# A change to a kernel

A Trainium2 kernel in raw Bass. Each change is traced through the code before it is run; then its result is given, and at the end why.

## The inputs

From the reference program:

~~~python
D_MODEL = 1024
BATCH = 1
SEQ = 256
DEPTH = 2
CHUNK = 64
N_MIXERS = 2
N_CONV_LAYERS = (DEPTH + 1) // 2
N_MLA_LAYERS = DEPTH // 2
D_FF = 2816
FFN_RES_WEIGHT = 0.5
CONV_WIDTH = 31
N_HEADS = 8
QK_NOPE = 128
QK_ROPE = 64
V_HEAD = 128
Q_LORA = 512
KV_LORA = 256
ROPE_THETA = 10000.0
Q_BLOCK = 128
RMS_EPS = 1e-6
POS_OFFSET_MAX = 65536
DEPTH_2 = 1
GRID_W = 64
CTX_LEN = 256
HG_HEADS = 4
HG_DK = 128
HG_DV = 128
HG_KEY = HG_HEADS * HG_DK
HG_VAL = HG_HEADS * HG_DV
HG_CHUNK = 64
ATT_HEADS = 8
ATT_KV_HEADS = 2
ATT_HEAD_DIM = 64
ATT_GROUPS = ATT_HEADS // ATT_KV_HEADS
ATT_Q = ATT_HEADS * ATT_HEAD_DIM
ATT_KV = ATT_KV_HEADS * ATT_HEAD_DIM
ROPE_AXIS_DIM = ATT_HEAD_DIM // 2
N_EXPERTS = 16
EC_CAPACITY_FACTOR = 2
EXPERT_FF = 1024
IN_SPLITS = (HG_KEY, HG_KEY, HG_KEY, HG_VAL, HG_VAL, ATT_Q, ATT_KV, ATT_KV, D_MODEL, D_MODEL)
IN_COLS = 3 * HG_KEY + 2 * HG_VAL + ATT_Q + 2 * ATT_KV + 2 * D_MODEL
N_MOD = 6
NORM_EPS = 1e-6
_drawn_inputs = setup_inputs
def setup_inputs(seed=0):
    out = dict(first_inputs(seed))
    for name, value in second_inputs(seed + 1).items():
        if name != "x":
            out[name + "_2"] = value
    return out
def setup_inputs(seed=0):
    import zlib
    import numpy as np
    out = dict(_drawn_inputs(seed))
    spreads = {}
    factors = {'ffn_norm1': 4.048,
     'mix_norm': 3.57,
     'ffn_norm2': 4.658,
     'conv_norm': 3.602,
     'mla_q_norm': 8.0,
     'mla_kv_norm': 8.0,
     'ctx_2': 4.542,
     'b_mod_2': 3.941,
     'norm2_g_2': 3.02,
     'hg_norm_g_2': 4.694,
     'q_norm_g_2': 8.0,
     'k_norm_g_2': 8.0}
    for name, (base, spread) in spreads.items():
        noise = np.random.default_rng([zlib.crc32(name.encode()), seed]).standard_normal(out[name].shape)
        drawn = base * np.exp(spread * noise) if base else spread * noise
        out[name] = __import__('jax').numpy.asarray(drawn.astype(out[name].dtype))
    for name, factor in factors.items():
        out[name] = (out[name] * factor).astype(out[name].dtype)
    return out
~~~

## The kernel

This version passes the check below. Parts that the changes do not touch are left out, as marked.

~~~python
from contextlib import ExitStack
import numpy as np
# ... lines 3 to 8 stand in the diff
ALU = mybir.AluOpType
ACT = mybir.ActivationFunctionType
AX_X = mybir.AxisListType.X
P = 128
D = 1024
KD = D // P
T = 256
TT = T // P
FF = 2816
EPS = 1e-6
SLOTS = 6
SLOT = 2048
FF_CHUNK = 256
FF_STEPS = FF // FF_CHUNK
CONV_W = 31
# ... lines 24 to 28 left out
N_MOD = 6
HG_HEADS = 4
ATT_HEADS, ATT_HD, ATT_KV = 8, 64, 2
ATT_SCALE = ATT_HD ** -0.5
EXPERTS, CAP, EFF = 16, 32, 1024
# ... lines 34 to 46 stand in the diff
ROWS_B = {"c_2": 0, "c_ctx_2": 8, "b_mod_2": 16, "norm1_g_2": 64, "norm2_g_2": 72, "hg_lb_logits_2": 80,
          "hg_norm_g_2": 96, "final_norm_g_2": 100}
N_ROWS_B = 108
CONST = {}
def constant_table():
# ... lines 52 to 81 left out
    at = 0
# ... lines 83 to 98 left out
def build(nc, x, positions, ffn_norm1, ffn1_w1, ffn1_w3, ffn1_w2, mix_norm, ffn_norm2, ffn2_w1, ffn2_w3, ffn2_w2,
# ... lines 100 to 111 left out
    with ExitStack() as ctx:
        def sb(name, shape, dt=F32):
            return ctx.enter_context(nc.sbuf_tensor(name, shape, dt))
        sems = {}
        def sem(name):
            if name not in sems:
                sems[name] = ctx.enter_context(nc.semaphore(name))
            return sems[name]
        ps = ctx.enter_context(nc.psum_tensor("banks", [P, 8, 512], F32))
        def banks(first, n):
            return ps[:, first:first + n, :].rearrange("p b c -> p (b c)")
        ring = sb("ring", [P, SLOTS, SLOT])
        h = sb("h", [P, KD, T])
        xn = sb("xn", [P, KD, 2 * T])
        squares = sb("squares", [P, KD, 2 * T])
# ... lines 127 to 131 left out
        vec_b = sb("vec_b", [P, N_ROWS_B])
        qk_gain = sb("qk_gain", [P, 2])
        w_dw = sb("w_dw", [P, KD, CONV_W])
        mod = sb("mod", [P, N_MOD * KD, 2])
        gain_mod = sb("gain_mod", [P, 3, KD])
        tok = sb("tok", [P, TT, D])
        silu_gate = sb("silu_gate", [P, 2, 512])
        hidden = sb("hidden", [P, 2, 2, T])
# ... lines 140 to 142 left out
        zero_w = sb("zero_w", [P, 512], BF16)
        eps_col = sb("eps_col", [P, 1])
        lb_tmp = sb("lb_tmp", [P, 3, 2, HG_HEADS])
        floor = sb("floor", [P, 2, 2, HG_HEADS])
# ... lines 147 to 153 stand in the diff
        ident, ones = const("ident"), const("ones")
        class Region:
            def __init__(self):
                self.at = 0
            def take(self, *shape, rows=P):
                n = int(np.prod(shape))
                view = arena[0:rows, self.at:self.at + n]
                self.at += n
                assert self.at <= ARENA, self.at
                names = [f"d{i}" for i in range(len(shape))]
                if len(shape) > 1:
                    sizes = dict(zip(names, shape))
                    view = view.rearrange(f"p ({' '.join(names)}) -> p {' '.join(names)}", **sizes)
# ... lines 167 to 177 stand in the diff
        rope_in, rope_a, rope_b = r2.take(5, T), r2.take(5, T), r2.take(5, T)
        v_tok, o_mla = r2.take(TT, MLA_HEADS, VH), r2.take(MLA_HEADS, T)
        mla_p, mla_pt = r2.take(2, 384), r2.take(2, 3, P)
        cos_t, sin_t, ang, turns, pos_f = (r2.take(T) for _ in range(5))
        r3 = Region()
        hg_q = r3.take(HG_HEADS, T)
# ... lines 184 to 215 left out
        half_g, half_u, half_y, gate_act = r4.take(512), r4.take(512), r4.take(512), r4.take(512)
        gate_sum, up_sum, hid_e, y_e = r4.take(512), r4.take(512), r4.take(512), r4.take(512)
        hid_t = r4.take(KD, CAP)
        aff, aff_e = r4.take(TT, EXPERTS), r4.take(TT, EXPERTS)
        aff_t, work_a, work_b, chosen, slot_t = (r4.take(T) for _ in range(5))
# ... lines 221 to 236 stand in the diff
                ("aq", 10), ("aq", 11), ("ak", 12), ("av", 12)] + [("ga", 13 + i) for i in range(4)] + \
               [("gb", 17 + i) for i in range(4)]
# ... lines 239 to 242 left out
        def _(sp):
            def load(n, src, view, more=0):
                wait_free(sp, n, more)
                sp.dma_start(view, src).then_inc(slot_full[n % SLOTS], 16)
            def cols(n, w, first, width, k_tiles):
                load(n, w.rearrange("(k p) c -> p k c", p=P)[:, :, first:first + width],
# ... lines 249 to 259 stand in the diff
                def up(n, w, c, more):
                    wait_free(sp, n, more)
                    src = w.rearrange("(k p) (s c) -> s p k c", p=P, c=FF_CHUNK)[bass.ds(c, 1)]
                    sp.dma_start(slot(n).rearrange("p (k c) -> p k c", k=KD),
                                 src.rearrange("o p k c -> p (o k) c")).then_inc(slot_full[n % SLOTS], 16)
                def down(n, c, more):
                    wait_free(sp, n, more)
                    src = w2.rearrange("(s k p) c -> s p k c", p=P, k=2)[bass.ds(c, 1)]
                    sp.dma_start(slot(n).rearrange("p (k c) -> p k c", k=2),
                                 src.rearrange("o p k c -> p (o k) c")).then_inc(slot_full[n % SLOTS], 16)
                up(n0, w1, 0, 0)
                up(n0 + 1, w3, 0, 0)
                with sp.Fori(0, FF_STEPS // 2) as i:
                    for j in range(2):
                        n = n0 + 2 + 3 * j
                        up(n, w1, 2 * i + (1 + j), 6 * i)
                        up(n + 1, w3, 2 * i + (1 + j), 6 * i)
                        down(n + 2, 2 * i + j, 6 * i)
                down(n0 + 32, FF_STEPS - 1, 0)
# ... lines 279 to 284 stand in the diff
            ffn(2)
            for j in range(4):
                cols(FIRST["mla_a"] + j, mla_w_a[0], 256 * j, 256 if j < 3 else ROPE, KD)
            for j in range(4):
                cols(FIRST["uq"] + j, mla_w_uq[0].rearrange("c h d -> c (h d)"), 384 * j, 384, 4)
# ... lines 290 to 302 left out
            with sp.Fori(0, EXPERTS) as e:
                for m, w in enumerate((w_exp_gate_2, w_exp_up_2, w_exp_down_2)):
                    for j in range(4):
                        n = FIRST["experts"] + 4 * m + j
                        wait_free(sp, n, 12 * e)
                        src = w[0].rearrange("e (j k p) c -> j e p k c", p=P, k=2)[j][bass.ds(e, 1)]
                        sp.dma_start(slot(n).rearrange("p (k c) -> p k c", k=2),
                                     src.rearrange("o p k c -> p (o k) c")).then_inc(slot_full[n % SLOTS], 16)
            for t in range(TT):
                sp.wait_ge(sem("rows_out"), 2 * t + 2)
                sp.dma_start(out[0].rearrange("(t p) d -> t p d", p=P)[t], tok[:, t, :]).then_inc(sem("stored"), 16)
            sp.wait_ge(sem("stored"), 16 * TT)
        @block.tensor
# ... lines 316 to 322 stand in the diff
                for t in range(TT):
                    last = pe.transpose(ps[:, 2 + k // 2, (k % 2) * T + t * P:(k % 2) * T + t * P + P],
                                        tok[:, t, k * P:k * P + P], ident)
            last.then_inc(sem("x_turned"), 1)
            pe.wait_ge(sem("rows_in"), 16 * (len(ROWS_A) + len(ROWS_B) + 1))
            pe.transpose(ps[:, 0, 0:N_ROWS_A], rows_a, ident[0:N_ROWS_A, 0:N_ROWS_A])
            pe.transpose(ps[:, 1, 0:N_ROWS_B], rows_b, ident[0:N_ROWS_B, 0:N_ROWS_B])
            for k in range(KD):
# ... lines 331 to 336 stand in the diff
                    last = mm(ps[:, 7, 2 * (4 * c + b):2 * (4 * c + b) + 2], mod_rows[:, c % 2, P * b:P * b + P],
                              const("cond_sel"), start=True, stop=True)
                last.then_inc(sem("mod_turned"), 1)
            pe.wait_ge(sem("cond_ready"), 1)
            for c in range(12):
                if c >= 2:
                    pe.wait_ge(sem("mod_copied"), c - 1)
                for half in range(2):
# ... lines 345 to 426 stand in the diff
            pe.wait_ge(sem("xn_ready"), 6)
            for j in range(4):
                n = FIRST["mla_a"] + j
# ... lines 430 to 441 left out
            pe.wait_ge(sem("xn_ready"), 8)
# ... lines 443 to 518 left out
            pe.wait_ge(sem("h_updated"), 6)
# ... lines 520 to 638 left out
            def att_values(u):
# ... lines 640 to 642 left out
                pair = hd // 2
# ... lines 644 to 718 left out
            with pe.Fori(0, EXPERTS) as e:
# ... lines 720 to 741 left out
                for d in range(KD):
                    half = d // 4
# ... lines 744 to 748 left out
            pe.wait_ge(sem("xn_ready"), 14)
# ... lines 750 to 755 left out
        def _(act):
            fn = act.activation
            for rows, table, inputs in ((rows_a, ROWS_A, vectors_a), (rows_b, ROWS_B, vectors_b)):
                for name, first in table.items():
                    src = as_rows(inputs[name])
                    act.dma_start(rows[first:first + src.shape[0], :], src).then_inc(sem("rows_in"), 16)
# ... lines 762 to 770 left out
            fn(h[:, :, :].rearrange("p k t -> p (k t)"), banks(2, 4), ACT.Copy).then_inc(sem("h_loaded"), 1)
            act.dma_start(tok[:, :, :], ctx_2[0].rearrange("(t p) d -> p t d", p=P)).then_inc(sem("ctx_in"), 16)
            act.wait_ge(sem("vectors_ready"), 1)
            fn(cond_pad[:, :, 0:2], vec_b[:, 0:2 * KD].rearrange("p (c k) -> p k c", c=2), ACT.Silu
# ... lines 775 to 785 stand in the diff
            def root(m, bank, dim, region=0, n=T):
                act.wait_ge(sem("sumsq_ready"), m)
                fn(std[:, region:region + n], ps[:, bank, 0:n], ACT.Ln, bias=eps_col[:, 0:1],
                   scale=1.0 / dim).then_inc(sem("log_ready"), 1)
                act.wait_ge(sem("log_ready"), m)
# ... lines 791 to 828 stand in the diff
            root(6, 4, D)
            act.wait_ge(sem("angles_ready"), 1)
            fn(sin_t, ang, ACT.Sin).then_inc(sem("trig_ready"), 1)
            fn(cos_t, turns, ACT.Sin).then_inc(sem("trig_ready"), 1)
            wait_done(act, FIRST["mla_a"] + 1)
            square(banks(0, 2).rearrange("p (k t) -> p k t", t=T), 0, T)
            wait_done(act, FIRST["mla_a"] + 2)
            square(banks(2, 1).rearrange("p (k t) -> p k t", t=T), 4, T)
            wait_done(act, FIRST["mla_a"] + 3)
# ... lines 838 to 840 left out
            for j in range(4):
                b = 5 if j % 2 == 0 else 0
                wait_done(act, FIRST["uq"] + j)
                fn(q_nope[:, 2 * j:2 * j + 2, :].rearrange("p a t -> p (a t)"), ps[:, b, :], ACT.Copy)
                fn(rope_in[:, j, :], ps[:, b + 1, 0:T], ACT.Copy).then_inc(sem("uq_taken"), 1)
# ... lines 846 to 858 left out
            def mla_copy(hd):
# ... lines 860 to 862 left out
                fn(mla_pt[:, hd % 2, :, :].rearrange("p b q -> p (b q)"), ps[:, 2 + hd % 2, 0:3 * P], ACT.Copy
                   ).then_inc(sem("mla_pt"), 1)
            for i in range(MLA_HEADS + 1):
                if i < MLA_HEADS:
# ... lines 867 to 873 stand in the diff
            root(10, 4, D)
            act.wait_ge(sem("ctx_turned"), 1)
            square(banks(0, 4).rearrange("p (k t) -> p k t", t=T), 0, T)
            root(11, 5, D, region=T)
            act.wait_ge(sem("xn_ready"), 10)
            square(h[:, :, :], 0, T)
            root(12, 6, D)
            for m, c, half in ((11, 1, 0), (12, 0, 1)):
                act.wait_ge(sem("xn_ready"), m)
# ... lines 883 to 934 left out
            fn(key_dec_t.rearrange("p d s c -> p (d s c)"), banks(0, 4), ACT.Copy).then_inc(sem("key_dec_t_ready"), 1)
            act.wait_ge(sem("state_product"), 1)
            fn(state0.rearrange("p d h v -> p (d h v)"), banks(4, 2), ACT.Copy).then_inc(sem("state_ready"), 1)
# ... lines 938 to 942 left out
            fn(o_sq.rearrange("p a t -> p (a t)"), banks(0, 2), ACT.Square).then_inc(sem("hg_sq_ready"), 1)
            act.wait_ge(sem("hg_sumsq"), 1)
            o_flat = o_hg.rearrange("p a t -> p (a t)")
            fn(o_flat, banks(2, 2), ACT.Ln, bias=eps_col[:, 0:1], scale=1.0 / P).then_inc(sem("hg_log"), 1)
# ... lines 947 to 949 left out
            fn(att_rinv, banks(4, 4), ACT.Ln, bias=eps_col[:, 0:1], scale=1.0 / ATT_HD).then_inc(sem("att_log"), 1)
# ... lines 951 to 971 left out
            fn(o_att.rearrange("p a t -> p (a t)"), banks(4, 2), ACT.Copy).then_inc(sem("o_att_ready"), 1)
            act.wait_ge(sem("h_updated"), 7)
            square(h[:, :, :], 0, T)
            root(13, 0, D)
            act.wait_ge(sem("xn_ready"), 13)
# ... lines 977 to 982 left out
            fn(tok[:, :, :].rearrange("p t d -> p (t d)"), banks(4, 4), ACT.Copy).then_inc(sem("rows_copied"), 1)
            for k in range(KD):
                act.wait_ge(sem("x_exp_product"), k + 1)
                fn(x_exp[:, k, :], ps[:, 4 + k % 4, :], ACT.Copy).then_inc(sem("x_exp_taken"), 1)
            act.wait_ge(sem("spread_taken"), EXPERTS // 2)
            act.wait_ge(sem("x_exp_taken"), KD)
            with act.Fori(0, EXPERTS) as e:
                n = FIRST["experts"]
                wait_done(act, n - 5, 12 * e)
                fn(x_cur[:, 0], x_exp[:, :, bass.ds(e * CAP, CAP)], ACT.Copy).then_inc(sem("x_cur_ready"), 1)
                wait_done(act, n + 3, 12 * e)
                fn(half_g[0:64, :], ps[64:128, 4, :], ACT.Copy).then_inc(sem("half_g_ready"), 1)
                act.wait_ge(sem("gate_sum_ready"), e + 1)
                fn(gate_act[0:64, :], gate_sum[0:64, :], ACT.Silu).then_inc(sem("gate_act_ready"), 1)
                wait_done(act, n + 7, 12 * e)
                fn(half_u[0:64, :], ps[64:128, 5, :], ACT.Copy).then_inc(sem("half_u_ready"), 1)
# ... lines 999 to 1002 left out
                fn(hid_t.rearrange("p (h c) s -> p h c s", h=2),
                   ps[:, 7, 0:256].rearrange("p (c h s) -> p h c s", c=4, h=2), ACT.Copy).then_inc(sem("hid_t_ready"), 1)
                wait_done(act, n + 11, 12 * e)
                fn(half_y[0:64, :], ps[64:128, 6, :], ACT.Copy).then_inc(sem("half_y_ready"), 1)
            act.wait_ge(sem("h_updated"), 8)
            square(h[:, :, :], 0, T)
            root(14, 4, D)
            for t in range(TT):
                for c in range(2):
                    act.wait_ge(sem("out_turned"), 2 * t + c + 1)
                    fn(tok[:, t, 512 * c:512 * c + 512], ps[:, 2 * t + c, :], ACT.Copy).then_inc(sem("rows_out"), 1)
        @block.vector
        def _(dve):
            steps = [0]
            def step(ins):
                ins.then_inc(sem("dve_step"), 1)
                steps[0] += 1
            def settle():
                dve.wait_ge(sem("dve_step"), steps[0])
            x_in = xn[:, :, T:2 * T]
            dve.memset(cond_pad, 0.0).then_inc(sem("pad_cleared"), 1)
# ... lines 1024 to 1028 left out
            dve.tensor_copy(w_dw[:, :, :].rearrange("p k w -> p (k w)"), ps[:, 6, 0:KD * CONV_W]
                            ).then_inc(sem("vectors_ready"), 1)
# ... lines 1031 to 1039 left out
            dve.tensor_tensor(b, lg[:, 1], m, ALU.subtract).then_inc(sem("floor_logits"), 1)
            dve.wait_ge(sem("floor_exp"), 1)
            step(dve.tensor_tensor(m, a, b, ALU.add))
            settle()
            step(dve.reciprocal(m, m))
            settle()
# ... lines 1046 to 1103 stand in the diff
                            step(dve.tensor_scalar(conv_acc[:, j, :], u, w_dw[:, j, 0:1], None, ALU.mult))
                            tap_done[j] = steps[0]
                        else:
                            dve.wait_ge(sem("dve_step"), tap_done[j])
                            ins = dve.scalar_tensor_tensor(conv_acc[:, j, :], u, w_dw[:, j, w:w + 1],
                                                           conv_acc[:, j, :], ALU.mult, ALU.add)
                            if w < CONV_W - 1:
                                step(ins)
# ... lines 1112 to 1121 stand in the diff
            step(dve.tensor_copy(pos_f, pos_i[:, :]))
            settle()
            step(dve.tensor_scalar(ang, pos_f, const("inv_freq"), None, ALU.mult))
            settle()
            step(dve.tensor_scalar(turns, ang, 1.0 / TWO_PI, ROUND_MAGIC, ALU.mult, ALU.add))
# ... lines 1127 to 1138 left out
            dve.wait_ge(sem("h_updated"), 4)
# ... lines 1140 to 1153 left out
            dve.tensor_tensor(rope_a, rope_a, rope_b, ALU.add).then_inc(sem("rope_ready"), 1)
# ... lines 1155 to 1174 left out
            for i in range(MLA_HEADS + 2):
# ... lines 1176 to 1178 left out
                    mla_norm(i)
                if i >= 2:
# ... lines 1181 to 1186 stand in the diff
            normed(11, xn[:, :, 0:T], banks(0, 4).rearrange("p (k t) -> p k t", t=T), gain_mod[:, 1, :], region=T)
            dve.wait_ge(sem("xn_ready"), 10)
            normed(12, x_in, h[:, :, :], gain_mod[:, 0, :])
# ... lines 1190 to 1267 left out
            dve.tensor_tensor(key_dec[:, 0], pre_c[:, 0, :, T:T + 1].to_broadcast([P, HG_HEADS, T]), pre_c[:, 0, :, 1:T + 1],
                              ALU.subtract).then_inc(sem("end_ready"), 1)
# ... lines 1270 to 1306 left out
            dve.tensor_tensor(att_kr[:, :, T:2 * T], rot[:, 4:6, :], sq[:, 4:6, :], ALU.add).then_inc(sem("att_ready"), 1)
# ... lines 1308 to 1329 left out
            dve.tensor_tensor(merged, merged, gate_b, ALU.add).then_inc(sem("merged_ready"), 1)
# ... lines 1331 to 1334 left out
            last.then_inc(sem("h_updated"), 1)
            dve.wait_ge(sem("h_updated"), 7)
# ... lines 1337 to 1353 left out
            src, other = aff_t, (work_a, work_b)
            for i in range(CAP // 8):
# ... lines 1356 to 1360 left out
                src = dst
# ... lines 1362 to 1384 left out
            with dve.Fori(0, EXPERTS) as e:
# ... lines 1386 to 1389 left out
                dve.tensor_tensor(up_sum[0:64, :], ps[0:64, 5, :], half_u[0:64, :], ALU.add).then_inc(sem("up_sum_ready"), 1)
# ... lines 1391 to 1394 left out
                dve.tensor_tensor(y_e[0:64, :], ps[0:64, 6, :], half_y[0:64, :], ALU.add).then_inc(sem("y_ready"), 1)
# ... lines 1396 to 1399 left out
            last.then_inc(sem("h_updated"), 1)
            dve.wait_ge(sem("h_updated"), 8)
# ... lines 1402 to 1421 left out
~~~

## The check

Each version is built for the chip and then run in the instruction-level simulator with its race detector on. The run must end, and the outputs must be finite and agree with the reference within bounds. A version can fail by a data race, a semaphore race, a deadlock, NaN or inf, wrong values, a read of memory that it has not written, or a refusal by the build. The simulator fills memory that was never written with NaN and refuses most reads of bytes that still belong to an earlier tile. The race detector takes semaphore waits and drains, with what follows from them, as order. Queue order serves between TensorE's matmuls and transposes, except in the row-tile case below; on another engine it does not order a compute instruction's write after an earlier compute instruction's read, whatever the distance. It also counts as data races, when nothing orders them, two engines on one PSUM bank and 32-partition quadrant, reads included; two matmuls from different row tiles of one tiling mode into one bank and quadrant; and two Pool instructions in which different Q7 cores both read or both write the same 16 partitions, the cores being counted from each operand's start partition. A wait on an engine's compute instruction covers its earlier compute instructions. Most reads of SBUF or PSUM bytes last written under another tensor's name are refused, padding included.

## Change 1, to the kernel above

~~~diff
--- before.py
+++ after.py
@@ -3,6 +3,7 @@
 import concourse.bass as bass
 from concourse import mybir
 F32 = mybir.dt.float32
+F32R = mybir.dt.float32r
 I32 = mybir.dt.int32
 U8 = mybir.dt.uint8
 BF16 = mybir.dt.bfloat16
@@ -34,13 +35,22 @@
 LEVELS = [64, 32, 16, 8, 4, 2, 1]
 ROUND_WIDE, ROUND_DIAG = len(LEVELS), len(LEVELS) + 1
 ROUNDS = len(LEVELS) + 2
-STREAM = [("mod", 24), ("ffn0", 33), ("pw1", 8), ("pw2", 4), ("ffn1", 33), ("ffn2", 33), ("mla_a", 4), ("uq", 4),
+STREAM = [("ffn0", 33), ("pw1", 8), ("mod", 24), ("pw2", 4), ("ffn1", 33), ("ffn2", 33), ("mla_a", 4), ("uq", 4),
           ("ukv", 2), ("mla_o", 4), ("ffn3", 33), ("w_in", 21), ("branch", 4), ("w_out", 4), ("experts", 12 * EXPERTS)]
 FIRST = {}
 _at = 0
 for _name, _n in STREAM:
     FIRST[_name] = _at
     _at += _n
+SPLIT = ("ffn0", "pw1", "pw2", "ffn1", "ffn2", "ffn3")
+HALF_BUFS = 4
+HALF = {}
+for _name, _n in STREAM:
+    if _name in SPLIT:
+        for _s in range(_n):
+            HALF[FIRST[_name] + _s] = 2 * len(HALF)
+X_SPLITS = {name: i for i, name in enumerate(SPLIT)}
+XN_HALF = {m: i + 1 for i, m in enumerate((1, 2, 3, 4, 5, 9))}
 ROWS_A = {"ffn_norm1": 0, "mix_norm": 16, "ffn_norm2": 32, "conv_norm": 48, "mla_q_norm": 56, "mla_kv_norm": 60,
           "final_norm": 62}
 N_ROWS_A = 70
@@ -147,7 +157,14 @@
         mla_stat = sb("mla_stat", [P, 4, MLA_HEADS, TT])
         att_stat = sb("att_stat", [P, 4, ATT_HEADS * TT])
         ARENA = 22100
+        arena_at = -(-nc.sbuf_base // 32) * 32
         arena = sb("arena", [P, ARENA])
+        LOW = (ARENA - HALF_BUFS * SLOT - 2 * KD * T - 8 * T) // 8 * 8
+        def split_tensor(name, shape, first):
+            return nc.alloc_sbuf_tensor_at(name, shape, F32R, offset=arena_at + 4 * first)
+        w_split = split_tensor("w_split", [P, HALF_BUFS, 2, SLOT // 2], LOW)
+        x_split = split_tensor("x_split", [P, 2, KD, T], LOW + HALF_BUFS * SLOT)
+        hid_split = split_tensor("hid_split", [P, 2, 2, 2, T], LOW + HALF_BUFS * SLOT + 2 * KD * T)
         def const(name, rows=P):
             a, b = CONST[name]
             return consts[0:rows, a:b]
@@ -167,11 +184,12 @@
                 return view
         r0 = Region()
         rows_a, rows_b, rows_dw = r0.take(P, rows=N_ROWS_A), r0.take(P, rows=N_ROWS_B), r0.take(D, rows=CONV_W)
-        cond_pad, mod_rows = r0.take(KD, 32), r0.take(2, 512)
         mask_in = r0.take(len(LEVELS) + 1, P).bitcast(I32)
         r1 = Region()
         PAD = CONV_W - 1
         conv_in, conv_acc, glu_sig = r1.take(KD, PAD + T), r1.take(KD, T), r1.take(2, 2 * T)
+        cond_pad, mod_rows = r1.take(KD, 32), r1.take(2, 512)
+        assert max(r0.at, r1.at) <= LOW
         r2 = Region()
         latent, latent_n = r2.take(6, T), r2.take(6, T)
         q_nope, k_nope = r2.take(MLA_HEADS, T), r2.take(MLA_HEADS, T)
@@ -221,16 +239,26 @@
         slot_tok = r4.take(TT, EXPERTS)
         top8 = r4.take(8)
         slot_full = [sem(f"slot_full_{i}") for i in range(SLOTS)]
-        slot_done = sem("slot_done")
+        slot_free = sem("slot_free")
+        half_done = sem("half_done")
         def wait_free(sp, n, more=0):
             if n >= SLOTS:
-                sp.wait_ge(slot_done, n - SLOTS + 1 + more)
+                sp.wait_ge(slot_free, n - SLOTS + 1 + more)
         def wait_full(pe, n, more=0):
             pe.wait_ge(slot_full[n % SLOTS], 16 * (n // SLOTS + 1) + more)
         def wait_done(eng, n, more=0):
-            eng.wait_ge(slot_done, n + 1 + more)
+            if n in HALF:
+                eng.wait_ge(half_done, HALF[n] + 2 + more)
+            else:
+                eng.wait_ge(slot_free, n + 1 + more)
         def slot(n):
             return ring[:, n % SLOTS, :]
+        def half_slot(n, o, columns):
+            if columns:
+                return slot(n).rearrange("p (k c) -> p k c", k=KD)[:, :, o * P:o * P + P]
+            return slot(n)[:, o * D:o * D + D].rearrange("p (k c) -> p k c", k=KD)
+        def half_part(n, o, part):
+            return w_split[:, (HALF[n] + o) % HALF_BUFS, part, :].rearrange("p (k c) -> p k c", k=KD)
         w_ffn = [(ffn1_w1[0], ffn1_w3[0], ffn1_w2[0]), (ffn2_w1[0], ffn2_w3[0], ffn2_w2[0]),
                  (ffn1_w1[1], ffn1_w3[1], ffn1_w2[1]), (ffn2_w1[1], ffn2_w3[1], ffn2_w2[1])]
         PROJ = [("q", 0), ("q", 1), ("ff", 2), ("ff", 3), ("fb", 4), ("fb", 5), ("i", 6), ("i", 7), ("g", 8), ("g", 9),
@@ -249,11 +277,6 @@
                      slot(n)[:, 0:k_tiles * width].rearrange("p (k c) -> p k c", k=k_tiles))
             sp.dma_start(consts[:, :], constants).then_inc(sem("consts_in"), 16)
             sp.dma_start(tok[:, :, :], x[0].rearrange("(t p) d -> p t d", p=P)).then_inc(sem("x_in"), 16)
-            for c in range(12):
-                for half in range(2):
-                    n = FIRST["mod"] + 2 * c + half
-                    load(n, w_mod_2[0].rearrange("(k p) c -> p k c", p=P)[:, 4 * half:4 * half + 4, 512 * c:512 * c + 512],
-                         slot(n).rearrange("p (k c) -> p k c", k=4))
             def ffn(f):
                 n0 = FIRST[f"ffn{f}"]
                 w1, w3, w2 = w_ffn[f]
@@ -279,6 +302,11 @@
             ffn(0)
             for j in range(KD):
                 cols(FIRST["pw1"] + j, conv_w_pw1[0], D * (j % 2) + 256 * (j // 2), 256, KD)
+            for c in range(12):
+                for half in range(2):
+                    n = FIRST["mod"] + 2 * c + half
+                    load(n, w_mod_2[0].rearrange("(k p) c -> p k c", p=P)[:, 4 * half:4 * half + 4, 512 * c:512 * c + 512],
+                         slot(n).rearrange("p (k c) -> p k c", k=4))
             for j in range(4):
                 cols(FIRST["pw2"] + j, conv_w_pw2[0], 256 * j, 256, KD)
             ffn(1)
@@ -316,7 +344,19 @@
         def _(pe):
             mm = pe.matmul
             def done(ins):
-                ins.then_inc(slot_done, 1)
+                ins.then_inc(slot_free, 1)
+            def wait_split(n, o, more_slots=0):
+                if o == 0:
+                    pe.wait_ge(sem("half_split"), HALF[n] // 2 + 1 + more_slots)
+                else:
+                    pe.wait_ge(slot_free, n + 1 + more_slots)
+            def mm3(out_, n, o, k, moving, start, stop, **kw):
+                hi, lo = half_part(n, o, 0)[:, k, :], half_part(n, o, 1)[:, k, :]
+                mm(out_, hi, moving(0), start=start, stop=False, **kw)
+                mm(out_, hi, moving(1), start=False, stop=False, **kw)
+                return mm(out_, lo, moving(0), start=False, stop=stop, **kw)
+            def wait_x(name):
+                pe.wait_ge(sem("x_split_ready"), 2 * X_SPLITS[name] + 2)
             pe.wait_ge(sem("consts_in"), 16)
             pe.wait_ge(sem("x_in"), 16)
             for k in range(KD):
@@ -331,6 +371,74 @@
                 last = pe.transpose(ps[:, 6, k * CONV_W:(k + 1) * CONV_W], rows_dw[:, k * P:k * P + P],
                                     ident[0:CONV_W, 0:CONV_W])
             last.then_inc(sem("rows_turned"), 1)
+            def sum_squares(m, k_tiles, n, bank, first=0):
+                pe.wait_ge(sem("squares_ready"), m)
+                for k in range(k_tiles):
+                    last = mm(ps[:, bank, 0:n], ones[:, 0:P], squares[:, first + k, 0:n],
+                              start=(k == 0), stop=(k == k_tiles - 1))
+                last.then_inc(sem("sumsq_ready"), 1)
+            x_in = xn[:, :, T:2 * T]
+            def ffn(f, norm):
+                n0 = FIRST[f"ffn{f}"]
+                steps = FF_STEPS * f
+                sum_squares(norm, KD, T, 4)
+                for b in range(4):
+                    mm(banks(b, 1), zero_w[:, 0:P], zero_w[:, :], start=True, stop=False, skip_group_check=True)
+                def up(n, bank, more):
+                    for o in range(2):
+                        wait_split(n, o, more)
+                        for k in range(KD):
+                            last = mm3(ps[:, bank, o * T:o * T + T], n, o, k, lambda part: x_split[:, part, k, :],
+                                       start=(k == 0), stop=(k == KD - 1))
+                        last.then_inc(half_done, 1)
+                def down(n, c, more_slot, more):
+                    pe.wait_ge(sem("hid_split_ready"), steps + c + 1 + more)
+                    for o in range(2):
+                        wait_split(n, o, more_slot)
+                        for d in range(KD):
+                            last = mm3(ps[:, d // 2, (d % 2) * T:(d % 2) * T + T], n, o, d,
+                                       lambda part: hid_split[:, c % 2, part, o, :],
+                                       start=False, stop=False, skip_group_check=True)
+                        last.then_inc(half_done, 1)
+                wait_x(f"ffn{f}")
+                up(n0, 4, 0)
+                up(n0 + 1, 6, 0)
+                with pe.Fori(0, FF_STEPS // 2) as i:
+                    for j in range(2):
+                        n = n0 + 2 + 3 * j
+                        b = 4 + (1 + j) % 2
+                        up(n, b, 6 * i)
+                        up(n + 1, b + 2, 6 * i)
+                        down(n + 2, j, 6 * i, 2 * i)
+                down(n0 + 32, FF_STEPS - 1, 0, 0)
+            def split_product(n, bank):
+                for o in range(2):
+                    wait_split(n, o)
+                    for k in range(KD):
+                        last = mm3(ps[:, bank, o * T:o * T + T], n, o, k, lambda part: x_split[:, part, k, :],
+                                   start=(k == 0), stop=(k == KD - 1))
+                    last.then_inc(half_done, 1)
+            def square_product(name, n_slots, src, bank0=0, k_tiles=KD, half_cols=256):
+                for j in range(n_slots):
+                    n = FIRST[name] + j
+                    wait_full(pe, n)
+                    per = half_cols // P
+                    for o in range(per):
+                        tile = j * per + o
+                        for k in range(k_tiles):
+                            last = mm(ps[:, bank0 + tile // 2, (tile % 2) * T:(tile % 2) * T + T],
+                                      slot(n)[:, k * half_cols + o * P:k * half_cols + o * P + P], src[:, k, :],
+                                      start=(k == 0), stop=(k == k_tiles - 1))
+                    done(last)
+            pe.wait_ge(sem("vectors_ready"), 1)
+            ffn(0, 1)
+            sum_squares(2, KD, T, 4)
+            wait_x("pw1")
+            for j in range(KD):
+                n = FIRST["pw1"] + j
+                if j >= 4 and j % 2 == 0:
+                    pe.wait_ge(sem("glu_ready"), j // 2 - 1)
+                split_product(n, j % 4)
             def turn_mod(c):
                 pe.wait_ge(sem("mod_copied"), c + 1)
                 for b in range(4):
@@ -345,82 +453,17 @@
                     n = FIRST["mod"] + 2 * c + half
                     wait_full(pe, n)
                     for j in range(4):
-                        last = mm(ps[32 * j:32 * j + 32, c % 2, :], cond_pad[:, 4 * half + j, :],
+                        last = mm(ps[32 * j:32 * j + 32, 5 + c % 2, :], cond_pad[:, 4 * half + j, :],
                                   slot(n)[:, 512 * j:512 * j + 512], start=(half == 0), stop=(half == 1))
                     done(last)
                 if c >= 1:
                     turn_mod(c - 1)
             turn_mod(11)
-            def sum_squares(m, k_tiles, n, bank, first=0):
-                pe.wait_ge(sem("squares_ready"), m)
-                for k in range(k_tiles):
-                    last = mm(ps[:, bank, 0:n], ones[:, 0:P], squares[:, first + k, 0:n],
-                              start=(k == 0), stop=(k == k_tiles - 1))
-                last.then_inc(sem("sumsq_ready"), 1)
-            x_in = xn[:, :, T:2 * T]
-            def ffn(f, norm):
-                n0 = FIRST[f"ffn{f}"]
-                steps = FF_STEPS * f
-                sum_squares(norm, KD, T, 4)
-                pe.wait_ge(sem("xn_ready"), norm)
-                for b in range(4):
-                    mm(banks(b, 1), zero_w[:, 0:P], zero_w[:, :], start=True, stop=False, skip_group_check=True)
-                def up(n, bank, more):
-                    wait_full(pe, n, more)
-                    for half in range(2):
-                        for k in range(KD):
-                            last = mm(ps[:, bank, half * T:half * T + T],
-                                      slot(n)[:, k * FF_CHUNK + half * P:k * FF_CHUNK + half * P + P], x_in[:, k, :],
-                                      start=(k == 0), stop=(k == KD - 1))
-                    done(last)
-                def down(n, c, more_slot, more):
-                    wait_full(pe, n, more_slot)
-                    pe.wait_ge(sem("hidden_ready"), steps + c + 1 + more)
-                    for k in range(2):
-                        for d in range(KD):
-                            last = mm(ps[:, d // 2, (d % 2) * T:(d % 2) * T + T],
-                                      slot(n)[:, k * D + d * P:k * D + d * P + P], hidden[:, c % 2, k, :],
-                                      start=False, stop=False, skip_group_check=True)
-                    done(last)
-                up(n0, 4, 0)
-                up(n0 + 1, 6, 0)
-                with pe.Fori(0, FF_STEPS // 2) as i:
-                    for j in range(2):
-                        n = n0 + 2 + 3 * j
-                        b = 4 + (1 + j) % 2
-                        up(n, b, 16 * i)
-                        up(n + 1, b + 2, 16 * i)
-                        down(n + 2, j, 16 * i, 2 * i)
-                down(n0 + 32, FF_STEPS - 1, 0, 0)
-            def square_product(name, n_slots, src, bank0=0, k_tiles=KD, half_cols=256):
-                for j in range(n_slots):
-                    n = FIRST[name] + j
-                    wait_full(pe, n)
-                    per = half_cols // P
-                    for o in range(per):
-                        tile = j * per + o
-                        for k in range(k_tiles):
-                            last = mm(ps[:, bank0 + tile // 2, (tile % 2) * T:(tile % 2) * T + T],
-                                      slot(n)[:, k * half_cols + o * P:k * half_cols + o * P + P], src[:, k, :],
-                                      start=(k == 0), stop=(k == k_tiles - 1))
-                    done(last)
-            pe.wait_ge(sem("start_done"), 3)
-            ffn(0, 1)
-            sum_squares(2, KD, T, 4)
-            pe.wait_ge(sem("xn_ready"), 2)
-            for j in range(KD):
-                n = FIRST["pw1"] + j
-                wait_full(pe, n)
-                if j >= 4 and j % 2 == 0:
-                    pe.wait_ge(sem("glu_ready"), j // 2 - 1)
-                for o in range(2):
-                    for k in range(KD):
-                        last = mm(ps[:, j % 4, o * T:o * T + T], slot(n)[:, k * 256 + o * P:k * 256 + o * P + P],
-                                  x_in[:, k, :], start=(k == 0), stop=(k == KD - 1))
-                done(last)
             sum_squares(3, KD, T, 4)
-            pe.wait_ge(sem("conv_silu"), 1)
-            square_product("pw2", 4, x_in)
+            wait_x("pw2")
+            for j in range(4):
+                split_product(FIRST["pw2"] + j, j)
+            pe.wait_ge(sem("mod_ready"), 3)
             ffn(1, 4)
             ffn(2, 5)
             sum_squares(6, KD, T, 4)
@@ -775,11 +818,6 @@
                ).then_inc(sem("cond_ready"), 1)
             act.wait_ge(sem("floor_logits"), 1)
             fn(lb_tmp[:, 0:2], lb_tmp[:, 0:2], ACT.Exp).then_inc(sem("floor_exp"), 1)
-            for c in range(12):
-                wait_done(act, FIRST["mod"] + 2 * c + 1)
-                if c >= 2:
-                    act.wait_ge(sem("mod_turned"), c - 1)
-                fn(mod_rows[:, c % 2, :], ps[:, c % 2, :], ACT.Copy).then_inc(sem("mod_copied"), 1)
             def square(src, first, n):
                 k_tiles = src.shape[1]
                 fn(squares[:, first:first + k_tiles, 0:n], src, ACT.Square).then_inc(sem("squares_ready"), 1)
@@ -791,38 +829,92 @@
                 fn(rstd[:, region:region + n], std[:, region:region + n], ACT.Exp, scale=-0.5
                    ).then_inc(sem("rstd_ready"), 1)
             x_in = xn[:, :, T:2 * T]
+            def split_hi(n, o, columns=True, more_halves=0, more_full=0):
+                q = HALF[n] + o
+                if q >= HALF_BUFS:
+                    act.wait_ge(half_done, q - HALF_BUFS + 1 + more_halves)
+                if o == 0:
+                    if n >= 1 and n - 1 not in HALF:
+                        act.wait_ge(slot_free, n)
+                    wait_full(act, n, more_full)
+                fn(half_part(n, o, 0), half_slot(n, o, columns), ACT.Copy).then_inc(sem("half_hi"), 1)
+            def split_hi_slot(n, columns=True):
+                for o in range(2):
+                    split_hi(n, o, columns)
+            def x_hi(norm):
+                for g in range(2):
+                    if g == 0:
+                        act.wait_ge(sem("xn_half"), XN_HALF[norm])
+                    else:
+                        act.wait_ge(sem("xn_ready"), norm)
+                    fn(x_split[:, 0, 4 * g:4 * g + 4, :], x_in[:, 4 * g:4 * g + 4, :], ACT.Copy).then_inc(sem("x_hi"), 1)
             def ffn(f, norm):
                 n0 = FIRST[f"ffn{f}"]
                 steps = FF_STEPS * f
+                split_hi_slot(n0)
+                if f > 0:
+                    act.wait_ge(sem("h_updated"), {1: 2, 2: 3, 3: 5}[f])
                 square(h[:, :, :], 0, T)
+                split_hi_slot(n0 + 1)
                 root(norm, 4, D)
+                x_hi(norm)
                 def gate(n, c, more_slot, more):
                     wait_done(act, n, more_slot)
                     if c > 0:
                         act.wait_ge(sem("hidden_ready"), steps + c + more)
                     fn(silu_gate[:, c % 2, :], ps[:, 4 + c % 2, :], ACT.Silu).then_inc(sem("silu_ready"), 1)
+                def hidden_hi(c, more):
+                    act.wait_ge(sem("hidden_ready"), steps + c + 1 + more)
+                    fn(hid_split[:, c % 2, 0, :, :], hidden[:, c % 2, :, :], ACT.Copy).then_inc(sem("hid_hi"), 1)
                 gate(n0, 0, 0, 0)
                 with act.Fori(0, FF_STEPS // 2) as i:
                     for j in range(2):
-                        gate(n0 + 2 + 3 * j, 1 + j, 6 * i, 2 * i)
+                        n = n0 + 2 + 3 * j
+                        for s in range(3):
+                            for o in range(2):
+                                split_hi(n + s, o, s < 2, 12 * i, 16 * i)
+                            if s == 0:
+                                hidden_hi(j, 2 * i)
+                        gate(n, 1 + j, 12 * i, 2 * i)
+                split_hi_slot(n0 + 32, columns=False)
+                hidden_hi(FF_STEPS - 1, 0)
             act.wait_ge(sem("h_loaded"), 1)
             ffn(0, 1)
+            split_hi_slot(FIRST["pw1"])
             act.wait_ge(sem("h_updated"), 1)
             square(h[:, :, :], 0, T)
+            split_hi_slot(FIRST["pw1"] + 1)
             root(2, 4, D)
+            x_hi(2)
             for i in range(KD // 2):
+                if i < KD // 2 - 1:
+                    split_hi_slot(FIRST["pw1"] + 2 * i + 2)
+                    split_hi_slot(FIRST["pw1"] + 2 * i + 3)
                 wait_done(act, FIRST["pw1"] + 2 * i + 1)
                 if i >= 2:
                     act.wait_ge(sem("glu_ready"), i - 1)
                 fn(glu_sig[:, i % 2, :], ps[:, (2 * i + 1) % 4, :], ACT.Sigmoid).then_inc(sem("glu_sig_ready"), 1)
+            for c in range(12):
+                wait_done(act, FIRST["mod"] + 2 * c + 1)
+                if c >= 2:
+                    act.wait_ge(sem("mod_turned"), c - 1)
+                fn(mod_rows[:, c % 2, :], ps[:, 5 + c % 2, :], ACT.Copy).then_inc(sem("mod_copied"), 1)
+            split_hi_slot(FIRST["pw2"])
+            split_hi_slot(FIRST["pw2"] + 1)
             act.wait_ge(sem("conv_done"), KD)
             square(conv_acc, 0, T)
             root(3, 4, D)
-            act.wait_ge(sem("xn_ready"), 3)
-            fn(x_in, x_in, ACT.Silu).then_inc(sem("conv_silu"), 1)
-            act.wait_ge(sem("h_updated"), 2)
+            for g in range(2):
+                if g == 0:
+                    act.wait_ge(sem("xn_half"), XN_HALF[3])
+                else:
+                    act.wait_ge(sem("xn_ready"), 3)
+                x_g = x_in[:, 4 * g:4 * g + 4, :]
+                fn(x_split[:, 0, 4 * g:4 * g + 4, :], x_g, ACT.Silu)
+                fn(x_g, x_g, ACT.Silu).then_inc(sem("x_hi"), 1)
+            split_hi_slot(FIRST["pw2"] + 2)
+            split_hi_slot(FIRST["pw2"] + 3)
             ffn(1, 4)
-            act.wait_ge(sem("h_updated"), 3)
             ffn(2, 5)
             act.wait_ge(sem("h_updated"), 4)
             square(h[:, :, :], 0, T)
@@ -867,7 +959,6 @@
                     mla_exp(i)
                 if i >= 1:
                     mla_copy(i - 1)
-            act.wait_ge(sem("h_updated"), 5)
             ffn(3, 9)
             act.wait_ge(sem("h_updated"), 6)
             square(h[:, :, :], 0, T)
@@ -1046,58 +1137,88 @@
             step(dve.tensor_tensor(floor[:, 0], a, m, ALU.mult))
             settle()
             step(dve.tensor_scalar(floor[:, 1], floor[:, 0], -1.0, 1.0, ALU.mult, ALU.add))
-            dve.wait_ge(sem("mod_turned"), 12)
-            bias = vec_b[:, ROWS_B["b_mod_2"]:ROWS_B["b_mod_2"] + 48].unsqueeze(2).to_broadcast([P, 48, 2])
-            step(dve.tensor_tensor(mod[:, :, :], ps[:, 7, 0:96].rearrange("p (f c) -> p f c", c=2), bias, ALU.add))
-            settle()
-            for i, (first, c, g) in enumerate(((KD, 0, "norm1_g_2"), (KD, 1, "norm1_g_2"), (4 * KD, 0, "norm2_g_2"))):
-                ins = dve.scalar_tensor_tensor(gain_mod[:, i, :], mod[:, first:first + KD, c], 1.0,
-                                               vec_b[:, ROWS_B[g]:ROWS_B[g] + KD], ALU.add, ALU.mult)
-                ins.then_inc(sem("start_done"), 1)
-            dve.wait_ge(sem("start_done"), 3)
             def normed(m, dst, src, gain, region=0):
                 dve.wait_ge(sem("rstd_ready"), m)
                 k_tiles = dst.shape[1]
                 for k in range(k_tiles):
                     last = dve.scalar_tensor_tensor(dst[:, k, :], src[:, k, :], gain[:, k:k + 1],
                                                     rstd[:, region:region + T], ALU.mult, ALU.mult)
+                    if m in XN_HALF and k == 3:
+                        last.then_inc(sem("xn_half"), 1)
                 last.then_inc(sem("xn_ready"), 1)
+            def x_lo(name):
+                for g in range(2):
+                    dve.wait_ge(sem("x_hi"), 2 * X_SPLITS[name] + g + 1)
+                    hi, lo = (x_split[:, part, 4 * g:4 * g + 4, :] for part in range(2))
+                    dve.tensor_tensor(lo, x_in[:, 4 * g:4 * g + 4, :], hi.bitcast(F32), ALU.subtract
+                                      ).then_inc(sem("x_split_ready"), 1)
+            def split_lo(n, o, columns=True, more_halves=0):
+                dve.wait_ge(sem("half_hi"), HALF[n] + o + 1 + more_halves)
+                ins = dve.tensor_tensor(half_part(n, o, 1), half_slot(n, o, columns), half_part(n, o, 0).bitcast(F32),
+                                        ALU.subtract)
+                ins.then_inc(sem("half_split") if o == 0 else slot_free, 1)
+            def split_lo_slot(n, columns=True):
+                for o in range(2):
+                    split_lo(n, o, columns)
             def gains(name, layer=0):
                 return vec_a[:, ROWS_A[name] + KD * layer:ROWS_A[name] + KD * layer + KD]
-            def ffn(f, norm, gain):
+            def ffn(f, norm, gain, after=None):
                 n0 = FIRST[f"ffn{f}"]
                 done = FF_STEPS * f
+                split_lo_slot(n0 + 1)
                 normed(norm, x_in, h[:, :, :], gain)
+                x_lo(f"ffn{f}")
                 def combine(n, c, more_slot, more):
                     dve.wait_ge(sem("silu_ready"), done + c + 1 + more)
                     wait_done(dve, n, more_slot)
                     dve.tensor_tensor(hidden[:, c % 2, :, :].rearrange("p k t -> p (k t)"), silu_gate[:, c % 2, :],
                                       ps[:, 6 + c % 2, :], ALU.mult).then_inc(sem("hidden_ready"), 1)
-                combine(n0 + 1, 0, 0, 0)
+                    dve.wait_ge(sem("hid_hi"), done + c + 1 + more)
+                    dve.tensor_tensor(hid_split[:, c % 2, 1, :, :], hidden[:, c % 2, :, :],
+                                      hid_split[:, c % 2, 0, :, :].bitcast(F32), ALU.subtract
+                                      ).then_inc(sem("hid_split_ready"), 1)
                 with dve.Fori(0, FF_STEPS // 2) as i:
                     for j in range(2):
-                        combine(n0 + 3 + 3 * j, 1 + j, 6 * i, 2 * i)
+                        n = n0 + 2 + 3 * j
+                        for s in range(3):
+                            for o in range(2):
+                                split_lo(n + s, o, s < 2, 12 * i)
+                            if s == 0:
+                                combine(n - 1 - (j > 0), j, 12 * i, 2 * i)
+                split_lo_slot(n0 + 32, columns=False)
+                combine(n0 + 30, FF_STEPS - 1, 0, 0)
+                if after is not None:
+                    split_lo_slot(after)
                 wait_done(dve, n0 + 32)
                 hf = h[:, :, :].rearrange("p k t -> p (k t)")
                 dve.scalar_tensor_tensor(hf, banks(0, 4), 0.5, hf, ALU.mult, ALU.add).then_inc(sem("h_updated"), 1)
-            def add_product(last_slot):
+            def add_product(last_slot, after=None):
+                if after is not None:
+                    split_lo_slot(after)
                 wait_done(dve, last_slot)
                 hf = h[:, :, :].rearrange("p k t -> p (k t)")
                 dve.tensor_tensor(hf, banks(0, 4), hf, ALU.add).then_inc(sem("h_updated"), 1)
-            ffn(0, 1, gains("ffn_norm1", 0))
+            split_lo_slot(FIRST["ffn0"])
+            ffn(0, 1, gains("ffn_norm1", 0), after=FIRST["pw1"])
             dve.wait_ge(sem("h_updated"), 1)
             step(dve.memset(conv_in[:, :, 0:PAD], 0.0))
+            split_lo_slot(FIRST["pw1"] + 1)
             normed(2, x_in, h[:, :, :], gains("mix_norm", 0))
+            x_lo("pw1")
+            split_lo_slot(FIRST["pw1"] + 2)
+            split_lo_slot(FIRST["pw1"] + 3)
             tap_done = {}
-            for pair in range(KD // 2):
+            def glu(pair):
                 dve.wait_ge(sem("glu_sig_ready"), pair + 1)
                 dve.tensor_tensor(conv_in[:, 2 * pair:2 * pair + 2, PAD:PAD + T],
                                   ps[:, (2 * pair) % 4, :].rearrange("p (a t) -> p a t", t=T),
                                   glu_sig[:, pair % 2, :].rearrange("p (a t) -> p a t", t=T), ALU.mult
                                   ).then_inc(sem("glu_ready"), 1)
-                dve.wait_ge(sem("glu_ready"), pair + 1)
-                settle()
-                for w in range(CONV_W):
+            def taps(pair, first, last):
+                if first == 0:
+                    dve.wait_ge(sem("glu_ready"), pair + 1)
+                    settle()
+                for w in range(first, last):
                     for j in (2 * pair, 2 * pair + 1):
                         u = conv_in[:, j, w:w + T]
                         if w == 0:
@@ -1112,10 +1233,40 @@
                                 tap_done[j] = steps[0]
                             else:
                                 ins.then_inc(sem("conv_done"), 1)
+            glu(0)
+            taps(0, 0, 4)
+            split_lo_slot(FIRST["pw1"] + 4)
+            taps(0, 4, 8)
+            split_lo_slot(FIRST["pw1"] + 5)
+            glu(1)
+            taps(0, 8, 12)
+            split_lo_slot(FIRST["pw1"] + 6)
+            taps(0, 12, 16)
+            split_lo_slot(FIRST["pw1"] + 7)
+            taps(0, 16, CONV_W)
+            glu(2)
+            taps(1, 0, CONV_W)
+            glu(3)
+            taps(2, 0, CONV_W)
+            taps(3, 0, CONV_W)
+            split_lo_slot(FIRST["pw2"])
+            split_lo_slot(FIRST["pw2"] + 1)
             normed(3, x_in, conv_acc, gains("conv_norm"))
-            add_product(FIRST["pw2"] + 3)
+            x_lo("pw2")
+            split_lo_slot(FIRST["pw2"] + 2)
+            split_lo_slot(FIRST["pw2"] + 3)
+            dve.wait_ge(sem("mod_turned"), 12)
+            bias = vec_b[:, ROWS_B["b_mod_2"]:ROWS_B["b_mod_2"] + 48].unsqueeze(2).to_broadcast([P, 48, 2])
+            step(dve.tensor_tensor(mod[:, :, :], ps[:, 7, 0:96].rearrange("p (f c) -> p f c", c=2), bias, ALU.add))
+            settle()
+            for i, (first, c, g) in enumerate(((KD, 0, "norm1_g_2"), (KD, 1, "norm1_g_2"), (4 * KD, 0, "norm2_g_2"))):
+                ins = dve.scalar_tensor_tensor(gain_mod[:, i, :], mod[:, first:first + KD, c], 1.0,
+                                               vec_b[:, ROWS_B[g]:ROWS_B[g] + KD], ALU.add, ALU.mult)
+                ins.then_inc(sem("mod_ready"), 1)
+            dve.wait_ge(sem("mod_ready"), 3)
+            add_product(FIRST["pw2"] + 3, after=FIRST["ffn1"])
             dve.wait_ge(sem("h_updated"), 2)
-            ffn(1, 4, gains("ffn_norm2", 0))
+            ffn(1, 4, gains("ffn_norm2", 0), after=FIRST["ffn2"])
             dve.wait_ge(sem("h_updated"), 3)
             ffn(2, 5, gains("ffn_norm1", 1))
             dve.wait_ge(sem("positions_in"), 16)
@@ -1181,6 +1332,7 @@
                     mla_take(i - 2)
             add_product(FIRST["mla_o"] + 3)
             dve.wait_ge(sem("h_updated"), 5)
+            split_lo_slot(FIRST["ffn3"])
             ffn(3, 9, gains("ffn_norm2", 1))
             dve.wait_ge(sem("h_updated"), 6)
             normed(10, h[:, :, :], h[:, :, :], gains("final_norm"))
~~~

### Trace

1. The hunks in order.
- `F32R` is added.
- `STREAM` puts "ffn0" first and "mod" after "pw1". `HALF` numbers weight halves, and `X_SPLITS` and `XN_HALF` number the activation splits.
- `w_split`, `x_split` and `hid_split` are F32R tensors laid over the top of the arena from `LOW`.
- `cond_pad` and `mod_rows` move from r0 to r1.
- `slot_done` becomes `slot_free` and `half_done`. `wait_done` chooses between them.
- SP loads the mod weights after pw1.
- PE gets `wait_split`, three matmuls per product, and mod in banks 5 and 6.
- ACT writes high parts (`half_hi`, `x_hi`, `hid_hi`). DVE writes low parts (`half_split`, `slot_free`, `x_split_ready`, `hid_split_ready`).
- The conv taps are interleaved with splits, and `mod_ready` replaces `start_done`.

2. Space. `LOW` = (22100 - 8192 - 4096 - 2048) rounded down to a multiple of 8, which is 7760. `w_split` takes 4*2*1024 = 8192 words, `x_split` 4096 and `hid_split` 2048, ending at 22096 of 22100. r1 holds 8*286 + 2048 + 1024 = 5360 words, plus 256 + 1024 = 6640, and r0 is smaller. The `assert max(r0.at, r1.at) <= LOW` holds, and the three tensors do not overlap each other.

3. Names. Does any split tensor get read before being written under its own name? `fn(half_part(n, o, 0), ...)` writes the high part before `half_hi`. DVE reads it after `dve.wait_ge(sem("half_hi"), ...)`, and PE reads both parts after `half_split` or `slot_free`. `x_split` and `hid_split` follow the same chain through `x_hi` and `hid_hi`. No bytes are read stale there.

4. Split buffers. In ffn0 the slots are 0, 1, then 2..7 per trip, then 32. `HALF[2]` = 4, so the first loop half is q = 4 and the wait is `half_done` >= 4 - 4 + 1 + 12i. Trip 0 asks 1, trip 1 asks 13, the last trip (i = 4) asks 49. Twelve halves per trip is a multiple of 4, so the buffer index repeats. Since q is at least 4 for every loop slot, the guard `if q >= HALF_BUFS` never drops a wait inside the loop.

5. Does `slot_free` mix PE and DVE increments? Inside ffn0 and pw1 only DVE increments it, once per slot. From pw1 to mod, PE has waited for `slot_free` >= n + 1 on the last pw1 slot before it calls `done` for mod. From mod to pw2, ACT runs `act.wait_ge(slot_free, n)` before the first high part, and DVE follows `half_hi`. The two producers are ordered at these boundaries.

6. Ring refills by SP. `FIRST["ffn0"]` was 24 and is now 0. The function reads `if n >= SLOTS: sp.wait_ge(slot_free, n - SLOTS + 1 + more)`, with `SLOTS` = 6. In the `sp.Fori` body, `n = n0 + 2 + 3 * j`, so the six loads carry the Python numbers 2, 3, 4 (j = 0) and 5, 6, 7 (j = 1). Is the guard still right when the same body is repeated? It is evaluated once, on the first trip's number.

7. By hand. Before the loop, slots 0 and 1 load without a wait, which is right.
- Trip 0: numbers 2, 3, 4, 5 load freely. Number 6 waits `slot_free` >= 1, and number 7 waits >= 2.
- Trip 1: the real slots are 8 to 13. Number 2 (real slot 8, ring position 2) should wait for `slot_free` >= 3. Its `more` is 6, but `n >= SLOTS` is false for n = 2, so no wait instruction exists. Numbers 3, 4 and 5 likewise have none. Numbers 6 and 7 wait for 7 and 8.
- Trip 4 has the same four unguarded loads.

In the old stream n was 26 to 31 for ffn0, so every load had its wait.

8. Does another wait order the refill of position 2? The last one SP passed is `slot_free` >= 2. That is DVE's low part of slot 1's second half, which follows ACT's high part of slot 1 and thus `slot_full[1]`. It does not cover slot 2. ACT reads slot 2 only inside its loop, after `root(norm, 4, D)`, `x_hi(norm)` and `gate(n0, 0, 0, 0)`, in `fn(half_part(n, o, 0), half_slot(n, o, columns), ...)`. DVE's low-part read comes later still. So SP may issue real slot 8's DMA into `ring[:, 2, :]` before either read.

9. Even the two writes of position 2 are unordered. SP never waits on the first DMA's `slot_full[2]`, directly or through a consumer. The Trainium skill's DMA page states that two DMAs through the same engine and queue are not ordered as to their writes; only a wait on the completion semaphore orders them. So neither the write after write nor the write after ACT's and DVE's reads has an edge.

10. The semaphore side: both DMAs add 16 to `slot_full[2]`, while ACT's `wait_full(act, 2, 0)` asks for 16. Increments from the second DMA can help to meet that wait, which the same DMA page warns about for two DMAs in flight on one semaphore. This is a second face of the same missing wait. The second DMA's bytes are written before its completion increment, so the memory conflict comes first in the natural sequence, though a report of the semaphore is conceivable.

11. Remaining places, briefly. Mod uses banks 5 and 6 while the conv uses banks 0 to 3 and the norm bank 4, and `mod_copied` guards reuse. `wait_split` on a first half asks `HALF[n] // 2 + 1 + 6i`, matching one `half_split` per slot. `hidden_hi(j, 2 * i)` reuses the `hid_split` buffer of chunk c - 2. ACT has already waited in an intervening `split_hi` on `half_done` past that chunk's down product for most of this distance: in trip 1, `split_hi` of number 2, second half, asks `half_done` >= 14, and chunk 0's down (slot 4) ends at 10. That closes it.

12. The other uses of `wait_free` in loops have n of at least 6: ffn1, ffn2 and ffn3 begin far later, and the experts later still. Only ffn0 is affected. An operand refusal at build cannot be settled from the alias calls, but fp32r operands are paired with fp32r throughout `mm3`.

13. Forecast. Four of the six ring loads in ffn0's SP loop lose their free-slot wait on every trip after the first, so weight DMAs overwrite ring slots with no order against the earlier DMA and the ACT and DVE reads. This holds on every schedule and appears at trip 1 of the first feed-forward. A data race is expected first; a semaphore race on `slot_full[2]` is the nearest alternative.

Verdict before the run: it fails with a data race (chance of passing: 3 in 100).

### Result

The version failed with a data race.

~~~text
RaceCondition: Single-core race (core 0)
WRITE(ring) without proper synchronization with prior op WRITE(ring) that updates slot_full_2 to 16, but this WRITE only waited on slot_full_2 >= 0. Both are SDMA packets (numbered per (queue, engine) ring, over the whole run, in the order their producers registered them): prior is packets on HWDGE queue of SP (qSPDynamicHW) engines 0,1,2,3,4,5,6,7,8,9,10,11,12,13,14,15 (#4 on engine 0); current is packets on HWDGE queue of SP (qSPDynamicHW) engines 0,1,2,3,4,5,6,7,8,9,10,11,12,13,14,15 (#10 on engine 0): same ring (engine 0), but no packet from #4 up to (not including) #10 carries DMB or WB,  [cut]
Prior Instruction I-72 :  SP DMACopy out=[dt.float32@ring_set+4096:[[12288, 128], [256, 8], [1, 256]], R64[SP_bcreg0_lo:SP_bcreg0_hi]] in=[dt.float32@in_ffn1_w1_set:R[SP_tmp_70][[2816, 128], [360448, 8], [1, 256]], R64[SP_bcreg0_lo:SP_bcreg0_hi]] queue=qSPDynamicHW mode=Copy oob_is_err=True cce_op=AluOpType.bypass single_packet=False ant_dge_precooked=True  update:S[slot_full_2]+=16
Current Instruction I-72 :  SP DMACopy out=[dt.float32@ring_set+4096:[[12288, 128], [256, 8], [1, 256]], R64[SP_bcreg0_lo:SP_bcreg0_hi]] in=[dt.float32@in_ffn1_w1_set:R[SP_tmp_70][[2816, 128], [360448, 8], [1, 256]], R64[SP_bcreg0_lo:SP_bcreg0_hi]] queue=qSPDynamicHW mode=Copy oob_is_err=True cce_op=AluOpType.bypass single_packet=False ant_dge_precooked=True  update:S[slot_full_2]+=16
~~~

## Trying a fix

Step 7 found it: the write of `ring` waited on `slot_full_2` >= 0 after packet #4's increment to 16. Peeling the first trip gives every looped load number at least 8 and threshold at least 3, never negative. The pw2 `Silu` pair gets its own read-before-write wait.

~~~diff
--- before.py
+++ after.py
@@ -293,10 +293,15 @@
                 up(n0, w1, 0, 0)
                 up(n0 + 1, w3, 0, 0)
-                with sp.Fori(0, FF_STEPS // 2) as i:
+                for j in range(2):
+                    n = n0 + 2 + 3 * j
+                    up(n, w1, 1 + j, 0)
+                    up(n + 1, w3, 1 + j, 0)
+                    down(n + 2, j, 0)
+                with sp.Fori(0, FF_STEPS // 2 - 1) as i:
                     for j in range(2):
-                        n = n0 + 2 + 3 * j
-                        up(n, w1, 2 * i + (1 + j), 6 * i)
-                        up(n + 1, w3, 2 * i + (1 + j), 6 * i)
-                        down(n + 2, 2 * i + j, 6 * i)
+                        n = n0 + 8 + 3 * j
+                        up(n, w1, 2 * i + (3 + j), 6 * i)
+                        up(n + 1, w3, 2 * i + (3 + j), 6 * i)
+                        down(n + 2, 2 * i + (2 + j), 6 * i)
                 down(n0 + 32, FF_STEPS - 1, 0)
             ffn(0)
@@ -911,5 +916,6 @@
                     act.wait_ge(sem("xn_ready"), 3)
                 x_g = x_in[:, 4 * g:4 * g + 4, :]
-                fn(x_split[:, 0, 4 * g:4 * g + 4, :], x_g, ACT.Silu)
+                fn(x_split[:, 0, 4 * g:4 * g + 4, :], x_g, ACT.Silu).then_inc(sem("conv_silu_hi"), 1)
+                act.wait_ge(sem("conv_silu_hi"), g + 1)
                 fn(x_g, x_g, ACT.Silu).then_inc(sem("x_hi"), 1)
             split_hi_slot(FIRST["pw2"] + 2)
~~~

Real slot 8 + 6i now waits for `slot_free` >= 3 + 6i, so every refill follows the low part of its predecessor. Four trips end at slot 31 and column chunk 10, and slot 32 follows unchanged. The new wait also orders the in-place `Silu` after the earlier read of `x_g`. The remaining risks are left-out start-up writes that `start_done` used to cover, and the values. Chance of passing: 79 in 100.

The patched version passed the check.

The run confirms that the restored waits on `slot_free` clear the race; it was not run on a chip. Peeling the first trip cures the fault and keeps the whole change. The wait between the two pw2 `Silu` instructions has its own ground: the first reads `x_g`, the second writes it, and under the check queue order on ACT does not order a write after an earlier read. The message shown did not name that pair. The forecast's risk over start-up writes was a guess at left-out lines.

## Why change 1 failed

The deciding rule is the Trainium skill's DMA page: writes of two DMAs on one engine and queue are not ordered without a wait on the completion semaphore. A wait on `slot_free` supplies that through the consumers. Before the change the 24 mod slots came first, so `ffn0` looped over n = 26 to 31 and the guard never dropped a wait. A chip would be exposed too, since weights can be replaced before ACT reads them (not run).

The trace in hindsight. The forecast was right. Steps 6 to 9 decided it, and the patched version confirms the missing wait. The trace did not look at the pw2 `Silu` pair, whose second instruction overwrites `x_g` with no wait after the first one's read.

Step 9 overstates: "SP never waits on the first DMA's `slot_full[2]`, directly or through a consumer". That holds up to the overwrite; later in trip 1 the load numbered 6 waits for `slot_free` >= 7, which covers slot 2 through its consumers.

Step 10's mixed increments on `slot_full[2]` have the same cause; the patched version has lost them, as its `slot_free` >= 3 follows ACT's wait. The pass also settles step 12's doubt about a build refusal of the alias tensors.

To carry over. When a stream of ring slots is reordered, recheck every Python guard on the slot number inside a hardware loop: it is decided once from the first trip's number, so in a loop starting within the first `SLOTS` slots the loads numbered below `SLOTS` have no wait on any later trip.
